# A change to a kernel

A Trainium2 kernel in raw Bass. Each change is traced through the code before it is run; then its result is given, and at the end why.

## The inputs

From the reference program:

~~~python
D_MODEL = 1024
BATCH = 1
SEQ = 512
DEPTH = 2
DEC_BATCH = 8
DEC_SEQ = 8
PAST_LEN = 512
PAGE_SIZE = 128
HEAD_DIM = 64
NSA_HEADS = D_MODEL // (2 * HEAD_DIM)
NSA_KV = 2
NSA_QPG = NSA_HEADS // NSA_KV
NSA_WIDTH = NSA_HEADS * HEAD_DIM
NSA_KV_WIDTH = NSA_KV * HEAD_DIM
CMP_LEN = 32
CMP_STRIDE = 16
CMP_HIDDEN = 2 * HEAD_DIM
SEL_LEN = 64
N_SELECT = 16
WINDOW = 512
NSA_CHUNK = 64
FORCE_SCORE = 1e9
RWKV_HEADS = D_MODEL // (2 * HEAD_DIM)
RWKV_WIDTH = RWKV_HEADS * HEAD_DIM
DECAY_LORA = 64
AAA_LORA = 64
GATE_LORA = 128
RWKV_PROJ = 3 * RWKV_WIDTH + DECAY_LORA + AAA_LORA + GATE_LORA
NSA_PROJ = NSA_WIDTH + 6 * NSA_KV_WIDTH + 3 * NSA_HEADS
EVEN_PROJ = NSA_PROJ + RWKV_PROJ
MIX_WIDTH = NSA_WIDTH + RWKV_WIDTH
CONV_WIDTH = D_MODEL
CONV_K = 3
D_FF = ((8 * D_MODEL // 3 + 255) // 256) * 256
FFN_CONV_K = 3
NUM_BUCKETS = 32
MAX_DISTANCE = 128
N_EVEN = (DEPTH + 1) // 2
N_ODD = DEPTH // 2
RMS_EPS = 1e-6
GN_EPS = 64e-5
~~~

The reference program's inputs, by name, type and shape:

~~~text
x_prompt: float32 [1, 512, 1024]
x_sample: float32 [8, 8, 1024]
cache_cmp_kv: float32 [40, 1, 128, 2, 2, 64]
cache_slc_kv: float32 [40, 1, 128, 2, 2, 64]
cache_win_kv: float32 [8, 1, 512, 2, 2, 64]
state_rwkv_wkv: float32 [8, 1, 8, 64, 64]
state_rwkv_shift: float32 [8, 1, 1792]
state_conv: float32 [8, 1, 2, 1024]
state_ffn_conv: float32 [8, 2, 2, 2816]
page_table: int32 [8, 4]
norm_mix: float32 [2, 1024]
norm_ffn: float32 [2, 1024]
rel_bias: float32 [32, 8]
w_in_even: float32 [1, 1024, 3096]
w_out_even: float32 [1, 1024, 1024]
q_norm: float32 [1, 64]
k_norm: float32 [1, 3, 64]
phi_pe: float32 [1, 2, 32, 64]
phi_w1: float32 [1, 2, 32, 64, 128]
phi_w2: float32 [1, 2, 128, 64]
rwkv_mu: float32 [1, 1792]
rwkv_w0: float32 [1, 512]
rwkv_w2: float32 [1, 64, 512]
rwkv_a0: float32 [1, 512]
rwkv_a2: float32 [1, 64, 512]
rwkv_g2: float32 [1, 128, 512]
rwkv_kk: float32 [1, 512]
rwkv_ka: float32 [1, 512]
rwkv_rk: float32 [1, 8, 64]
rwkv_ln_w: float32 [1, 512]
rwkv_ln_b: float32 [1, 512]
w_in_odd: float32 [1, 1024, 3072]
conv_w: float32 [1, 3, 1024]
w_out_odd: float32 [1, 1024, 1024]
ffn_up: float32 [2, 1024, 5632]
ffn_conv: float32 [2, 3, 2816]
ffn_down: float32 [2, 2816, 1024]
~~~

## The kernel

This version passes the check below. Parts that the changes do not touch are left out, as marked.

~~~python
import concourse.bass as bass
from concourse import mybir
import numpy as np
import math
from contextlib import ExitStack
F32 = mybir.dt.float32
F32R = mybir.dt.float32r
I32 = mybir.dt.int32
ALU = mybir.AluOpType
ACT = mybir.ActivationFunctionType
AX = mybir.AxisListType
D = 1024
KT = D // 128
TP = 512
NB, TS = 8, 8
NS = NB * TS
T = TP + NS
HT = T // 2
TPAD = 640
DFF = 2816
FT = DFF // 128
HD = 64
NH = 8
# ... lines 24 to 27 left out
EPS = 1e-6
# ... lines 29 to 33 left out
NBK = 32
RVL = 1168
RV0 = 638
BTW = 1040
V_MIX, V_FFN, V_CONV, V_MU, V_W0, V_A0, V_KK, V_KA, V_RK, V_LNW, V_LNB, V_ROWS = 0, 16, 32, 56, 70, 74, 78, 82, 86, 90, 94, 98
def tables():
# ... lines 40 to 65 left out
    return dict(onehot=onehot, masked=masked, masks=masks, keep=keep, seqmask=seq, headones=head, headsum=hsum,
                headback=hback, ident2=eye[:, :64] + eye[:, 64:], center=eye - head / 64,
                ident=eye, flip=eye[::-1].copy(), wmask=wmask)
class Chain:
    def __init__(self, sem):
        self.sem, self.n, self.loop = sem, 0, None
# ... lines 72 to 87 left out
def build(nc, a, o, k):
# ... lines 89 to 91 left out
    def at(name, shape, dt, offset):
        names[0] += 1
        return nc.alloc_sbuf_tensor_at(f"{name}_{names[0]}", shape, dt, offset=offset)
# ... lines 95 to 101 left out
    def sem(name):
        if name not in sems:
            sems[name] = nc.alloc_semaphore(name)
        return sems[name]
# ... lines 106 to 111 left out
    with ctx:
# ... lines 113 to 116 left out
        xT = fixed("xT", [128, KT, T])
        ident = fixed("ident", [128, 128])
        ones = fixed("ones", [128, 128])
        vec = fixed("vec", [128, V_ROWS])
        ffnw = fixed("ffnw", [128, 2, 3, FT])
        convst = fixed("convst", [128, NB, 2, KT])
        ffnst = fixed("ffnst", [128, 2, NB, 2, FT])
# ... lines 124 to 126 left out
        R = base[0]
        END = nc.sbuf_usable_end
        class Region:
            def __init__(self, start):
                self.at = start + (-start) % 32
            def take(self, name, shape, dt=F32):
                size = 4 * int(np.prod(shape[1:]))
                t = at(name, shape, dt, self.at)
                self.at += size + (-size) % 32
                assert self.at <= END, (name, self.at - END)
                return t
        ps = ctx.enter_context(nc.psum_tensor("ps", [128, 8, 512], F32))
        rv_dram = nc.dram_tensor("rv", (NH, RVL), F32, kind="Internal").ap()
        gate_dram = nc.dram_tensor("gates", (NS, 24), F32, kind="Internal").ap()
# ... lines 141 to 154 left out
        st_nsa = stage(5, KT, 256, lambda s: cols(w_in, 0, KT, 256 * s, 256))
# ... lines 156 to 185 left out
        banks_free = [sem("banks_free_low"), sem("banks_free_high")]
# ... lines 187 to 195 left out
        def split_hi(act, st, p, q, m):
            g = st["base"] + p * m + q
            slot = (st["base"] + q) % 2
            act.wait_ge(w_loaded[slot], slot_count(st, p, q, m))
            if st["base"] + q >= 2:
                act.wait_ge(slab_done, g - 1)
            act.activation(slab_view(whi[slot], st), slab_view(raw[slot], st), ACT.Copy).then_inc(w_hi_ready, 1)
        def split_lo(pool, st, p, q, m):
            g = st["base"] + p * m + q
            slot = (st["base"] + q) % 2
            pool.wait_ge(w_hi_ready, g + 1)
            pool.tensor_tensor(slab_view(wlo[slot], st), slab_view(raw[slot], st),
                               slab_view(whi[slot], st).bitcast(F32), ALU.subtract).then_inc(w_lo_ready, 1)
        def follow(g):
            st = stage_at(g)
            return None if st is None else (st, 0, g - st["base"], st_period(st))
        def st_period(st):
            return 12 if st is st_odd else 16
        def loads_after(sp, g):
            for x in (g, g + 1):
                f = follow(x)
                if f is not None:
                    load_slab(sp, *f)
        def wait_banks(pe, st, p, q, m):
            pe.wait_ge(banks_free[q % 2], st["before"][q % 2] + q // 2 + 1 + p * (m // 2))
        def products(pe, st, p, q, m, bank, xs, xhi, xlo, ready=None, between=None):
# ... lines 222 to 226 left out
            for j in range(W // 128):
                if between is not None and j == 1:
                    between(pe)
                for t in range(st["kts"]):
                    if ready is not None and j == 0:
                        ready(pe, t)
                    c = t * W + j * 128
                    for n, (w, x) in enumerate(((whi, xhi), (whi, xlo), (wlo, xhi))):
                        for half in range(2):
                            last = pe.matmul(ps[:, bank + 2 * j + half, 0:HT], w[slot][:, c:c + 128],
# ... lines 237 to 258 stand in the diff
                return t
            pat = {3: "p a b -> p (a b)", 4: "p a b c -> p (a b c)", 5: "p a b c d -> p (a b c d)"}[n]
# ... lines 261 to 408 stand in the diff
        dr = Region(R)
        hhi_d, hlo_d = dr.take("h_hi", [128, KT, T], F32R), dr.take("h_lo", [128, KT, T], F32R)
        G0 = dr.at
        ghi_d, glo_d = dr.take("g_hi", [128, 12, T], F32R), dr.take("g_lo", [128, 12, T], F32R)
# ... lines 413 to 416 left out
        std_d = dr.take("std", [128, T])
        rstd_d = dr.take("rstd", [128, EW])
        rstd2_d = dr.take("rstd_sq", [128, EW])
        assert dr.at <= TOP - 4 * T * 3
        mr = Region(G0)
        mhi_d, mlo_d = mr.take("m_hi", [128, KT, T], F32R), mr.take("m_lo", [128, KT, T], F32R)
# ... lines 423 to 427 left out
        def residual(st, hhi, hlo, gain=None, first=None):
# ... lines 429 to 437 left out
            def scalar(act):
                if first:
                    first["act"](act)
                for g in range(1, n + 2):
# ... lines 442 to 445 left out
                    if gain is not None and g >= 2:
                        for f in range(J * (g - 2), J * (g - 1)):
                            act.wait_ge(x_done, s0 + f + 1)
                            act.activation(hhi_d[:, f, :], xT[:, f, :], ACT.Copy, scale=vec[:, gain + f:gain + f + 1]).then_inc(u_hi, 1)
                        for f in range(J * (g - 2), J * (g - 1)):
                            if s0 + f >= 2:
                                act.wait_ge(sq_added, s0 + f - 1)
                            act.activation(sq_slot[f % 2][:, :], xT[:, f, :], ACT.Square).then_inc(sq_set, 1)
            def gpsimd(pool):
                for g in range(1, n + 2):
# ... lines 456 to 459 left out
                    if gain is not None and g >= 2:
                        for f in range(J * (g - 2), J * (g - 1)):
                            pool.wait_ge(sq_set, s0 + f + 1)
                            if f == 0:
                                if n0:
                                    pool.wait_ge(ms_ps, n0)
                                pool.tensor_copy(sq_sum[:, :], sq_slot[0][:, :]).then_inc(sq_added, 1)
                            else:
                                pool.wait_ge(sq_added, s0 + f)
                                pool.tensor_tensor(sq_sum[:, :], sq_sum[:, :], sq_slot[f % 2][:, :], ALU.add).then_inc(sq_added, 1)
# ... lines 470 to 502 left out
        def rms_statistic(squared):
            n = rms_count[0]
            rms_count[0] += 1
            def ready(pe, t):
                pe.wait_ge(u_lo, 8 * n + t + 1)
# ... lines 508 to 514 left out
            def act_part(act):
                act.wait_ge(ms_taken, n + 1)
                act.activation(std_d[:, :], std_d[:, :], ACT.Sqrt).then_inc(rms_std, 1)
            def dve_part(dve):
                dve.wait_ge(ms_ps, n + 1)
                dve.tensor_scalar(std_d[:, :].rearrange("p (a t) -> p a t", a=2), ps[:, 6:8, 0:HT],
                                  1.0 / D, EPS, ALU.mult, ALU.add).then_inc(ms_taken, 1)
                dve.wait_ge(rms_std, n + 1)
                dve_chain(dve, dve.reciprocal(rstd_d[:, 0:TP], std_d[:, 0:TP]))
                dve_chain(dve, dve.reciprocal(in_y(rstd_d), std_d[:, TP:T].rearrange("p (b t) -> p b t", b=NB)))
                if squared:
                    dve_chain(dve, dve.tensor_tensor(rstd2_d[:, 0:YW], rstd_d[:, 0:YW], rstd_d[:, 0:YW], ALU.mult))
# ... lines 527 to 542 left out
        def ffn_up(l, st, f0, rms, pads=False):
            ext, y, gf, hhi, hlo, ghi, glo, rstd = ext_d, y_d, gf_d, hhi_d, hlo_d, ghi_d, glo_d, rstd_d
# ... lines 545 to 609 left out
            def ready(pe, t):
                pe.wait_ge(g_lo_ready, t0 + t + 1)
# ... lines 612 to 620 left out
        def conv_in(rms):
            hhi, hlo, mhi, mlo, cg, ext, y, gf, rstd, rstd2 = hhi_d, hlo_d, mhi_d, mlo_d, cg_d, ext_d, y_d, gf_d, rstd_d, rstd2_d
# ... lines 623 to 654 left out
            def scalar(act):
                for i, h in HALVES:
                    b0 = 4 * ((3 * h) % 2)
# ... lines 658 to 707 left out
            def ready(pe, t):
                pe.wait_ge(g_lo_ready, t0 + t + 1)
# ... lines 710 to 732 left out
                def _(sp):
                    for part in parts:
                        part["sync"](sp)
                @block.scalar
                def _(act):
                    for part in parts:
                        part["act"](act)
                @block.gpsimd
                def _(pool):
                    for part in parts:
                        part["pool"](pool)
                @block.tensor
                def _(pe):
                    for part in parts:
                        part["pe"](pe)
                @block.vector
                def _(dve):
                    for part in parts:
                        part["dve"](dve)
        def store_all():
            reg = Region(R)
# ... lines 754 to 757 left out
            with nc.Block() as block:
                @block.tensor
                def _(pe):
                    for n, (src, r, _) in enumerate(new_states):
                        if n >= 4:
                            pe.wait_ge(st_ev, n - 3)
                        pe.transpose(ps[0:r, n % 4, 0:128], src, ident[:, :]).then_inc(st_t, 1)
                    for n in range(10):
                        t, c = n // 2, n % 2
                        w = 128 if t < 4 else NS
                        if n >= 4:
                            pe.wait_ge(yt_ev, n - 3)
                        for q in range(4):
                            last = pe.transpose(ps[0:w, 4 + n % 4, 128 * q:128 * q + 128],
                                                xT[:, 4 * c + q, 128 * t:128 * t + w], ident[:, :])
                        last.then_inc(yt_t, 1)
                @block.scalar
                def _(act):
                    for n, (src, r, _) in enumerate(new_states):
                        act.wait_ge(st_t, n + 1)
                        act.copy(bufs[n][0:r, :], ps[0:r, n % 4, 0:128]).then_inc(st_ev, 1)
                @block.vector
                def _(dve):
                    for n in range(10):
                        t, c = n // 2, n % 2
                        w = 128 if t < 4 else NS
                        dve.wait_ge(yt_t, n + 1)
                        dve.tensor_copy(yt[0:w, t, 512 * c:512 * c + 512], ps[0:w, 4 + n % 4, :]).then_inc(yt_ev, 1)
                @block.sync
                def _(sp):
                    def states(lo, hi):
                        for n in range(lo, min(hi, len(new_states))):
                            sp.wait_ge(st_ev, n + 1)
                            for a0, a1, dst in new_states[n][2]:
                                sp.dma_start(dst, bufs[n][a0:a1, :]).then_inc(st_out_sem, 16)
# ... lines 793 to 799 left out
                    sp.dma_start(o["y_sample"].rearrange("b t d -> (b t) d"), yt[0:NS, 4, :]).then_inc(y_out, 16)
                    states(12, len(new_states))
                    sp.wait_ge(y_out, 80)
                    sp.wait_ge(st_out_sem, stores[0])
        def even_mixer():
            reg = Region(R)
# ... lines 806 to 820 stand in the diff
                pe.wait_ge(w_lo_ready, g + 1)
# ... lines 822 to 830 stand in the diff
                last.then_inc(slab_done, 1)
            def take_tok(dve, st, p, q, m, c0):
                g = st["base"] + p * m + q
                W, b = st["width"], 4 * (q % 2)
# ... lines 835 to 837 left out
                dve.tensor_copy(zq[:, 4, bass.ds(c0, W)], ps[:, b + 2, 0:W]).then_inc(banks_free[q % 2], 1)
            w_slots = nc.sbuf_base + (-nc.sbuf_base) % 64
            RAW0, WHI0, WHI1, WLO0, WLO1 = (w_slots + 4 * SLAB * n for n in (0, 2, 3, 4, 5))
            assert st_gate["base"] == 5 and st_rw["base"] == 6
            r = Region(E0)
# ... lines 843 to 849 left out
            EQ = r.at
# ... lines 851 to 854 left out
            TB = r.at
            KTc = r.take("segT", [128, 2, 8, 290])
            S = [r.take("seg", [128, 16, 256]), at("seg", [128, 16, 256], F32, RAW0)]
# ... lines 858 to 862 left out
            rm = Region(MIX + 4 * 4 * T + 8192)
            flip = rm.take("flip", [128, 128])
            pt = rm.take("pt", [1, 32], I32)
            assert rm.at <= MIX + 4 * KT * T
            rm = Region(MIX)
            hid = rm.take("hid", [128, 2, 288])
            kcn = rm.take("kcn", [128, 3, 128])
            pe_rows = rm.take("pe_rows", [16, 2, 128])
            gains = rm.take("gains", [128, 3, HD])
            w2 = rm.take("phi_w2", [128, 2, HD])
            gain_c = rm.take("gain_c", [128, HD])
            peT = rm.take("peT", [128, 2, 16])
            relb = rm.take("rel_bias", [NBK, NH])
            pe_bias = rm.take("pe_bias", [128, 2])
            kcs = rm.take("kcs", [128, 3, 2])
            assert rm.at <= MIX + 4 * 4 * T
            r = Region(TB)
            onehot, masked = r.take("onehot", [NBK, RVL]), r.take("masked", [NH, RVL])
            r = Region(TB)
            qsq = r.take("q_sq", [128, 5, 8, HD])
# ... lines 883 to 888 stand in the diff
            ev_d, ev_a = sem("segT_dve"), sem("segT_act")
            hid_done, hid_ready, c_done, peb_ps, peb_ready, kc_ready, kc_t = (sem(x) for x in (
                "hid_done", "hid_ready", "c_done", "peb_ps", "peb_ready", "kc_ready", "kc_t"))
            n_pool = a["cache_cmp_kv"].shape[0]
# ... lines 893 to 897 left out
            gate_out, gate_in, slc_out, rel_in = sem("gate_out"), sem("gate_in"), sem("slc_out"), sem("rel_in")
            rv_ps, rv_sb, rv_out = sem("rv_ps"), sem("rv_ready"), sem("rv_out")
            raw_out = sem("raw_out")
            rows_of = (128, 128, 32)
            def load_pages(sp, st):
                for b in range(16):
                    page = sp.value_load(pt[0:1, 16 * st + b:16 * st + b + 1], min_val=0, max_val=n_pool - 1)
                    src = a["cache_cmp_kv"][bass.ds(page, 1), 0].rearrange("o (m j) k g d -> (o m) j (k g d)", j=16)
                    sp.dma_start(S[st][8 * b:8 * b + 8, :, :], src).then_inc(s_in[st], 16)
            def regroup(copy, eng, n, g, done):
                kv, st = n // 3, n % 3
                rws = rows_of[st]
                if st < 2:
                    eng.wait_ge(s_in[st], 256)
                    src = S[st][0:rws, :, 128 * kv + 64 * g:128 * kv + 64 * g + 64]
                else:
                    eng.wait_ge(s2_in[kv], 16)
                    src = S2[kv][:, :, 64 * g:64 * g + 64]
                if n >= 1:
                    eng.wait_ge(seg_t, 4 * n - 2 + 2 * g)
                copy(segr[0:rws, g, :, :], src).then_inc(done, 1)
# ... lines 919 to 927 left out
            def head_squares(act, gi):
                z, sq, nh, s0 = head_view(gi)
                act.wait_ge(zq_taken, (2, 4, 5)[gi])
                if gi == 0:
                    act.wait_ge(rv_sb, 4)
                if gi == 2:
                    act.wait_ge(n_ms, 2)
                act.activation(sq[:, :, :, :], z, ACT.Square).then_inc(n_sq, 1)
            def head_root(act, gi):
                z, sq, nh, s0 = head_view(gi)
                act.wait_ge(n_ms, gi + 1)
                act.activation(rs[:, :, s0:s0 + nh], rs[:, :, s0:s0 + nh], ACT.Sqrt).then_inc(n_std, 1)
            def head_sums(dve, gi):
                z, sq, nh, s0 = head_view(gi)
                dve.wait_ge(n_sq, gi + 1)
                dve_chain(dve, dve.tensor_reduce(rs[:, :, s0:s0 + nh], sq[:, :, :, :], AX.X, ALU.add))
                dve.tensor_scalar(rs[:, :, s0:s0 + nh], rs[:, :, s0:s0 + nh], 1.0 / HD, EPS, ALU.mult, ALU.add).then_inc(n_ms, 1)
            def head_scale(dve, gi):
                z, sq, nh, s0 = head_view(gi)
                dve.wait_ge(n_std, gi + 1)
                dve_chain(dve, dve.reciprocal(rs[:, :, s0:s0 + nh], rs[:, :, s0:s0 + nh]))
                if gi == 0:
                    dve_chain(dve, dve.tensor_scalar(rs[:, :, 0:8], rs[:, :, 0:8], HD ** -0.5, None, ALU.mult))
                dve_chain(dve, dve.tensor_tensor(z, z, rs[:, :, s0:s0 + nh].rearrange("p t (h o) -> p t h o", o=1).to_broadcast([128, 5, nh, HD]), ALU.mult))
                gb = gains[:, gi, :].rearrange("p (a b d) -> p a b d", a=1, b=1).to_broadcast([128, 5, nh, HD])
                if gi == 0:
                    qn = qsq[:, :, :, :].rearrange("p t (h g) d -> p t h g d", g=2)
                    for g in range(2):
                        last = dve.tensor_tensor(qn[:, :, :, g, :], z[:, :, 4 * g:4 * g + 4, :], gb[:, :, 0:4, :], ALU.mult)
# ... lines 957 to 976 stand in the diff
                    bcast(gains[:, 1, :], a["k_norm"], HD, HD)
                    bcast(gains[:, 2, :], a["k_norm"], 2 * HD, HD)
                    load_slab(sp, st_nsa, 0, 3, 2)
# ... lines 980 to 984 left out
                    load_slab(sp, st_nsa, 0, 4, 2)
                    load_slab(sp, st_gate, 0, 0, 2)
                    sp.wait_ge(rv_sb, 4)
                    sp.dma_start(rv_dram, rv[:, :]).then_inc(rv_out, 16)
                    sp.wait_ge(zq_taken, 3)
                    kv_out(sp, 512, o["cmp_p"][0, 0], o["cmp_s"][:, 0].rearrange("b t k g d -> b t (k g d)"), raw_out)
                    sp.wait_ge(w_lo_ready, 6)
                    load_pages(sp, 1)
# ... lines 993 to 1033 stand in the diff
                        dve.nop().then_inc(zq_taken, 1)
                    def bias_rows(n):
                        dve.wait_ge(rv_ps, n + 1)
                        dve.tensor_tensor(rv[:, RC * n:RC * n + RC], ps[0:NH, 3 + 4 * (n % 2), 0:RC], masked[:, RC * n:RC * n + RC], ALU.add).then_inc(rv_sb, 1)
                    taken(st_nsa, 0, 0, 0)
                    dve.wait_ge(rel_in, 48)
                    bias_rows(0)
                    bias_rows(1)
                    taken(st_nsa, 0, 1, 256)
# ... lines 1043 to 1045 left out
                    taken(st_nsa, 1, 0, 512)
                    dve.wait_ge(n_in, 64)
                    head_scale(dve, 0)
                    taken(st_nsa, 1, 1, 768)
# ... lines 1050 to 1053 left out
            with nc.Block() as block:
                @block.sync
                def _(sp):
                    sp.wait_ge(raw_out, 16 * 9)
                    for kv in range(2):
                        src = o["cmp_p"][0, 0, :, kv].rearrange("(m j) g d -> m j (g d)", j=16)
                        sp.dma_start(S2[kv][:, :, :], src).then_inc(s2_in[kv], 16)
                    sp.wait_ge(g_sig, 1)
                    sp.dma_start(gate_dram, gp[0:NS, 4, :]).then_inc(gate_out, 16)
                    sp.wait_ge(gate_out, 16)
                    for grp in range(4):
                        for s2 in range(2):
                            src = bass.AP(gate_dram.tensor, (2 * grp + s2) * TS * 24, [[3, NH], [24, TS], [1, 3]])
                            sp.dma_start(gs[64 * s2:64 * s2 + 64, grp, :], src).then_inc(gate_in, 16)
# ... lines 1068 to 1071 left out
                def _(pe):
                    pe.wait_ge(c_in, 80)
                    for kv in range(2):
                        pe.transpose(ps[:, 7, 16 * kv:16 * kv + 16], pe_rows[:, kv, :], ident[0:16, 0:16]).then_inc(peb_ps, 1)
# ... lines 1076 to 1095 left out
                    def segments(n):
                        rws = rows_of[n % 3]
                        for u in range(4):
# ... lines 1099 to 1109 left out
                            for jj in range(4):
                                src = segr[0:rws, gg, 2 * (j0 + jj):2 * (j0 + jj) + 2, :].rearrange("p j d -> p (j d)")
# ... lines 1112 to 1218 left out
                def _(dve):
# ... lines 1220 to 1245 left out
                    for n in range(6):
# ... lines 1247 to 1250 left out
                        if n == 3:
# ... lines 1252 to 1259 left out
                            def scaled(rr, lo, hi):
                                nn = hi - lo
                                out = kcn[0:rr, lo:hi, :].rearrange("p n (g d) -> p (n g) d", g=2)
                                src = ps[0:rr, 6, 128 * lo:128 * hi].rearrange("p (n d) -> p n d", d=HD)
                                fac = kcs[0:rr, lo:hi, :].rearrange("p n (g o) -> p (n g) o", o=1).to_broadcast([rr, 2 * nn, HD])
                                dve_chain(dve, dve.tensor_tensor(out, src, fac, ALU.mult))
                                gn = gain_c[0:rr, :].rearrange("p (o d) -> p o d", o=1).to_broadcast([rr, 2 * nn, HD])
                                return dve.tensor_tensor(out, out, gn, ALU.mult)
# ... lines 1268 to 1271 left out
                        if n == 4:
# ... lines 1273 to 1275 left out
                            for g in range(2):
                                src = kcT[64 * g:64 * g + 64, 256:288]
# ... lines 1278 to 1281 left out
                    for n in range(2):
                        dve.wait_ge(q_ev, 5 + n)
                        for g in range(2):
                            for half in range(2):
                                rows = slice(64 * half, 64 * half + 64)
# ... lines 1287 to 1581 left out
                def _(pool):
                    split_lo(pool, *follow(st_rw["base"]))
# ... lines 1584 to 1698 left out
                def _(pool):
                    with pool.Fori(0, 3) as i:
                        split_lo(pool, st_rw, i, 1, 2)
                        split_lo(pool, st_rw, i, 2, 2)
                    split_lo(pool, *follow(st_rw["base"] + 7))
                @block.tensor
                def _(pe):
                    pe.wait_ge(sh_in, 16)
                    pe.transpose(ps[:, 4, 0:NB * RT], sh_rows[:, :], ident[0:NB * RT, 0:NB * RT]).then_inc(sh_t, 1)
                    for i in range(3):
                        for q in range(2):
                            if i == 0 and q == 1:
                                pe.wait_ge(sh_ev, 1)
                            products(pe, st_rw, i, q, 2, 4 * q, 0, hhi, hlo)
                    products(pe, st_rw, 3, 0, 2, 0, 0, hhi, hlo)
# ... lines 1714 to 1768 left out
                def _(sp):
                    sp.dma_start(w2[0:64, :], a["rwkv_w2"][0]).then_inc(k_in, 16)
                    sp.dma_start(w2[64:128, :], a["rwkv_a2"][0]).then_inc(k_in, 16)
                    sp.dma_start(hones[:, :], k["headones"]).then_inc(k_in, 16)
                    sp.dma_start(keep[:, :], k["keep"]).then_inc(k_in, 16)
                    sp.dma_start(hsum[:, :, :], k["headsum"]).then_inc(k_in, 16)
                    sp.dma_start(hback[:, :, :], k["headback"]).then_inc(k_in, 16)
                    sp.dma_start(eye2[:, :], k["ident2"]).then_inc(k_in, 16)
                    sp.wait_ge(k_in, 112)
# ... lines 1778 to 1961 left out
            with nc.Block() as block:
# ... lines 1963 to 2343 left out
                def _(dve):
# ... lines 2345 to 2350 left out
                    def sample():
# ... lines 2352 to 2374 left out
                        for c in G4:
                            b = 2 * (c % 2)
                            S = S0n[:, :, c, :]
# ... lines 2378 to 2506 left out
~~~

## The check

Each version is built for the chip and then run in the instruction-level simulator with its race detector on. The run must end, and the outputs must be finite and agree with the reference within bounds. A version can fail by a data race, a semaphore race, a deadlock, NaN or inf, wrong values, a read of memory that it has not written, or a refusal by the build. The simulator fills memory that was never written with NaN and refuses most reads of bytes that still belong to an earlier tile.

## Change 1, to the kernel above

~~~diff
--- before.py
+++ after.py
@@ -237,22 +237,7 @@
                                              x[:, xs + t, half * HT:(half + 1) * HT],
                                              start=(t == 0 and n == 0), stop=(t == st["kts"] - 1 and n == 2))
             last.then_inc(slab_done, 1)
-        tmp = Region(R)
-        xin = tmp.take("xin", [128, 5, D])
-        rows = [tmp.take("rows_vec", [V_ROWS, 128]), tmp.take("rows_f0", [66, 128]), tmp.take("rows_f1", [66, 128]),
-                tmp.take("rows_conv", [128, 128])]
-        rows_st = [[tmp.take(f"rows_st{l}{n}", [88, 128]) for n in range(4)] for l in range(2)]
-        x_in, x_tiles = sem("x_in"), sem("x_tiles")
-        small_in, small_t = sem("small_in"), sem("small_t")
-        start_ev, small_ev = sem("start_ev"), sem("small_ev")
-        consts_in = sem("consts_in")
         dve_chain, act_chain, pool_chain = Chain(sem("dve_chain")), Chain(sem("act_chain")), Chain(sem("pool_chain"))
-        ones_set = sem("ones_set")
-        jobs = [(rows[0], V_ROWS, vec[:, :]), (rows[1], 66, ffnw[:, 0, :, :]), (rows[2], 66, ffnw[:, 1, :, :]),
-                (rows[3], 128, convst[:, :, :, :])]
-        for l in range(2):
-            for n in range(4):
-                jobs.append((rows_st[l][n], 88, ffnst[:, l, 2 * n:2 * n + 2, :, :]))
         def flat(t):
             n = len(t.shape)
             if n == 2:
@@ -261,148 +246,11 @@
             return t.rearrange(pat)
         ext_ready, conv_done, gate_ready = sem("ext_ready"), sem("conv_done"), sem("gate_ready")
         g_f, g_hi_ready, g_lo_ready = sem("g_f"), sem("g_hi_ready"), sem("g_lo_ready")
-        with nc.Block() as block:
-            @block.sync
-            def _(sp):
-                sp.dma_start(ident[:, :], k["ident"]).then_inc(consts_in, 16)
-                for t in range(4):
-                    sp.dma_start(xin[:, t, :], a["x_prompt"][0, 128 * t:128 * t + 128, :]).then_inc(x_in, 16)
-                sp.dma_start(xin[0:NS, 4, :], a["x_sample"].rearrange("b t d -> (b t) d")).then_inc(x_in, 16)
-                loads_after(sp, 0)
-                def row_load(dst, src):
-                    sp.dma_start(dst, src).then_inc(small_in, 16)
-                v = rows[0]
-                row_load(v[V_MIX:V_MIX + 16, :], a["norm_mix"].rearrange("l (c p) -> (l c) p", p=128))
-                row_load(v[V_FFN:V_FFN + 16, :], a["norm_ffn"].rearrange("l (c p) -> (l c) p", p=128))
-                row_load(v[V_CONV:V_CONV + 24, :], a["conv_w"][0].rearrange("k (c p) -> (k c) p", p=128))
-                row_load(v[V_MU:V_MU + 14, :], a["rwkv_mu"].rearrange("l (c p) -> (l c) p", p=128))
-                for at_, name in ((V_W0, "rwkv_w0"), (V_A0, "rwkv_a0"), (V_KK, "rwkv_kk"), (V_KA, "rwkv_ka")):
-                    row_load(v[at_:at_ + 4, :], a[name].rearrange("l (c p) -> (l c) p", p=128))
-                row_load(v[V_RK:V_RK + 4, :], a["rwkv_rk"][0].rearrange("(c h) d -> c (h d)", h=2))
-                row_load(v[V_LNW:V_LNW + 4, :], a["rwkv_ln_w"].rearrange("l (c p) -> (l c) p", p=128))
-                row_load(v[V_LNB:V_LNB + 4, :], a["rwkv_ln_b"].rearrange("l (c p) -> (l c) p", p=128))
-                for l in range(2):
-                    row_load(rows[1 + l][:, :], a["ffn_conv"][l].rearrange("k (c p) -> (k c) p", p=128))
-                row_load(rows[3][:, :], a["state_conv"][:, 0].rearrange("b k (c p) -> (b k c) p", p=128))
-                for l in range(2):
-                    for n in range(4):
-                        for h in range(2):
-                            row_load(rows_st[l][n][44 * h:44 * h + 44, :],
-                                     a["state_ffn_conv"][2 * n + h, l].rearrange("k (c p) -> (k c) p", p=128))
-            @block.vector
-            def _(dve):
-                dve.memset(ones[:, :], 1.0).then_inc(ones_set, 1)
-                for s in banks_free:
-                    dve.nop().then_inc(s, 1)
-                for s in (ext_ready, conv_done, gate_ready, g_f, g_hi_ready, g_lo_ready):
-                    dve.nop().then_inc(s, 2)
-                for n in range(10):
-                    dve.wait_ge(x_tiles, n + 1)
-                    t, c = n // 2, n % 2
-                    w = 128 if t < 4 else NS
-                    dve.tensor_copy(xT[:, 4 * c:4 * c + 4, 128 * t:128 * t + w],
-                                    ps[:, n % 4, :].rearrange("p (c t) -> p c t", c=4)[:, :, 0:w]).then_inc(start_ev, 1)
-            @block.scalar
-            def _(act):
-                split_hi(act, *follow(0))
-                for n, (src, r, dst) in enumerate(jobs):
-                    act.wait_ge(small_t, n + 1)
-                    act.copy(flat(dst), ps[:, 4 + n % 4, 0:r]).then_inc(small_ev, 1)
-            @block.gpsimd
-            def _(pool):
-                split_lo(pool, *follow(0))
-            @block.tensor
-            def _(pe):
-                pe.wait_ge(consts_in, 16)
-                pe.wait_ge(x_in, 80)
-                for n in range(10):
-                    t, c = n // 2, n % 2
-                    w = 128 if t < 4 else NS
-                    if n >= 4:
-                        pe.wait_ge(start_ev, n - 3)
-                    for q in range(4):
-                        last = pe.transpose(ps[:, n % 4, 128 * q:128 * q + w],
-                                            xin[0:w, t, (4 * c + q) * 128:(4 * c + q + 1) * 128], ident[0:w, 0:w])
-                    last.then_inc(x_tiles, 1)
-                pe.wait_ge(small_in, 16 * (11 + 2 + 1 + 16))
-                for n, (src, r, dst) in enumerate(jobs):
-                    if n >= 4:
-                        pe.wait_ge(small_ev, n - 3)
-                    pe.transpose(ps[:, 4 + n % 4, 0:r], src[:, :], ident[0:r, 0:r]).then_inc(small_t, 1)
-        sq_ready, sq_used, ms_ready = sem("sq_ready"), sem("sq_used"), sem("ms_ready")
-        std_ready, h_f, h_hi_ready, h_lo_ready, ms_used = sem("std_ready"), sem("h_f"), sem("h_hi_ready"), sem("h_lo_ready"), sem("ms_used")
-        norms = [0]
         TOP = END - END % 32
         sq_sum = at("sq_sum", [128, T], F32, TOP - 4 * T)
         sq_slot = [at("sq_slot", [128, T], F32, TOP - 4 * T * (2 + n)) for n in range(2)]
         x_done, sq_set, sq_added = sem("x_done"), sem("sq_set"), sem("sq_added")
-        h_lo_dve = sem("h_lo_dve")
-        DVE_LO = (2, 5)
         squares = [0]
-        def norm(gain, hhi, hlo, region, summed=True):
-            reg = Region(region)
-            sq = None if summed else reg.take("sq", [128, 2, T])
-            hf = reg.take("hf", [128, 3, T])
-            std = reg.take("std", [128, T])
-            rstd = reg.take("rstd", [128, T])
-            i0 = norms[0]
-            norms[0] += 1
-            b0, n_pool, n_dve = 8 * i0, (KT - len(DVE_LO)) * i0, len(DVE_LO) * i0
-            def lo_ready(eng, c):
-                if c in DVE_LO:
-                    eng.wait_ge(h_lo_dve, n_dve + DVE_LO.index(c) + 1)
-                else:
-                    eng.wait_ge(h_lo_ready, n_pool + sum(x not in DVE_LO for x in range(c + 1)))
-            def act_part(act):
-                if not summed:
-                    for c in range(KT):
-                        if c >= 2:
-                            act.wait_ge(sq_used, c - 1)
-                        act.activation(sq[:, c % 2, :], xT[:, c, :], ACT.Square).then_inc(sq_ready, 1)
-                act.wait_ge(ms_used, i0 + 1)
-                act.activation(std[:, :], std[:, :], ACT.Sqrt).then_inc(std_ready, 1)
-                for c in range(KT):
-                    act.wait_ge(h_f, b0 + c + 1)
-                    act.copy(hhi[:, c, 0:T], hf[:, c % 3, :]).then_inc(h_hi_ready, 1)
-            def pe_part(pe):
-                if summed:
-                    pe.wait_ge(sq_added, 8 * squares[0])
-                    for half in range(2):
-                        last = pe.matmul(ps[:, half, 0:HT], ones[:, :], sq_sum[:, half * HT:(half + 1) * HT], start=True, stop=True)
-                    last.then_inc(ms_ready, 1)
-                    return
-                for c in range(KT):
-                    pe.wait_ge(sq_ready, c + 1)
-                    for half in range(2):
-                        last = pe.matmul(ps[:, half, 0:HT], ones[:, :], sq[:, c % 2, half * HT:(half + 1) * HT],
-                                         start=(c == 0), stop=(c == KT - 1))
-                    last.then_inc(sq_used, 1)
-                pe.nop().then_inc(ms_ready, 1)
-            def dve_part(dve):
-                if not summed:
-                    dve.wait_ge(sq_used, KT)
-                dve.wait_ge(ms_ready, i0 + 1)
-                dve.tensor_scalar(std[:, :].rearrange("p (a t) -> p a t", a=2), ps[:, 0:2, 0:HT],
-                                  1.0 / D, EPS, ALU.mult, ALU.add).then_inc(ms_used, 1)
-                dve.wait_ge(std_ready, i0 + 1)
-                dve_chain(dve, dve.reciprocal(rstd[:, :], std[:, :]))
-                for c in range(KT + 1):
-                    if c < KT:
-                        if c >= 3:
-                            lo_ready(dve, c - 3)
-                        dve.scalar_tensor_tensor(hf[:, c % 3, :], xT[:, c, :], vec[:, gain + c:gain + c + 1], rstd[:, :],
-                                                 ALU.mult, ALU.mult).then_inc(h_f, 1)
-                    if c - 1 in DVE_LO:
-                        dve.wait_ge(h_hi_ready, b0 + c)
-                        dve.tensor_tensor(hlo[:, c - 1, 0:T], hf[:, (c - 1) % 3, :], hhi[:, c - 1, 0:T].bitcast(F32),
-                                          ALU.subtract).then_inc(h_lo_dve, 1)
-            def pool_part(pool):
-                for c in range(KT):
-                    if c not in DVE_LO:
-                        pool.wait_ge(h_hi_ready, b0 + c + 1)
-                        pool.tensor_tensor(hlo[:, c, 0:T], hf[:, c % 3, :], hhi[:, c, 0:T].bitcast(F32),
-                                           ALU.subtract).then_inc(h_lo_ready, 1)
-            return dict(act=act_part, pe=pe_part, dve=dve_part, pool=pool_part, ready=lo_ready)
         EW = 2 + TP + NB * (TS + 2)
         YW = EW - 2
         H1 = TP - HT
@@ -806,15 +654,10 @@
             hhi, hlo = reg.take("h_hi", [128, KT, TPAD], F32R), reg.take("h_lo", [128, KT, TPAD], F32R)
             MIX = reg.at
             mixf = reg.take("mixf", [128, KT, T])
+            ZQ = reg.at
             zq = reg.take("zq", [128, 5, W_NSA])
             E0 = reg.at
-            pad_zero = sem("pad_zero")
-            with nc.Block() as block:
-                @block.vector
-                def _(dve):
-                    dve.memset(hhi[:, :, T:TPAD].bitcast(F32), 0.0).then_inc(pad_zero, 1)
-                    dve.memset(hlo[:, :, T:TPAD].bitcast(F32), 0.0).then_inc(pad_zero, 1)
-            def products_tok(pe, st, p, q, m, ready=None):
+            def products_tok(pe, st, p, q, m, before=None):
                 g = st["base"] + p * m + q
                 slot = (st["base"] + q) % 2
                 wait_banks(pe, st, p, q, m)
@@ -822,9 +665,9 @@
                 W = st["width"]
                 for tok in range(5):
                     out = ps[:, 4 * (q % 2) + tok // 2, 256 * (tok % 2):256 * (tok % 2) + W]
+                    if before is not None:
+                        before(tok)
                     for t in range(KT):
-                        if ready is not None and tok == 0:
-                            ready(pe, t)
                         for n, (w, x) in enumerate(((whi, hhi), (whi, hlo), (wlo, hhi))):
                             last = pe.matmul(out, x[:, t, 128 * tok:128 * tok + 128], w[slot][:, t * W:t * W + W],
                                              start=(t == 0 and n == 0), stop=(t == KT - 1 and n == 2))
@@ -883,6 +726,32 @@
             rv = r.take("rv_sb", [NH, RVL])
             ksq = r.take("k_sq", [128, 5, 2, HD])
             assert r.at <= TB + 4 * 2 * 8 * 290
+            XIN0 = TB + 4 * 2 * 8 * 290
+            xin = [at("x_in", [128, D], F32, XIN0 + 4 * D * n) for n in range(4)] + [at("x_in", [128, D], F32, EQ)]
+            xs = [at("x_scaled", [128, D], F32, ZQ + 4 * D * n) for n in range(5)]
+            xsq = at("x_square", [128, D], F32, ZQ + 4 * D * 5)
+            hf = [at("hf", [128, 4, 128], F32, MIX + 4 * 4 * T + 2048 * n) for n in range(4)]
+            rm = Region(MIX)
+            gain_row, gain0 = rm.take("gain_row", [KT, 128]), rm.take("gain_mix", [128, KT])
+            xss, xrs = rm.take("x_sum_sq", [128, 5]), rm.take("x_rstd", [128, 5])
+            assert rm.at <= MIX + 2304
+            row_at = [EQ + 4 * D + 512 * n for n in range(8)] + [E0 + 512 * n for n in range(4)]
+            rows = [at("rows_vec", [V_ROWS, 128], F32, row_at[0]), at("rows_f0", [66, 128], F32, row_at[1]),
+                    at("rows_f1", [66, 128], F32, row_at[2]), at("rows_conv", [128, 128], F32, row_at[3])]
+            rows_st = [[at(f"rows_st{l}{n}", [88, 128], F32, row_at[4 + 4 * l + n]) for n in range(4)] for l in range(2)]
+            jobs = [(rows[0], V_ROWS, vec[:, :]), (rows[1], 66, ffnw[:, 0, :, :]), (rows[2], 66, ffnw[:, 1, :, :]),
+                    (rows[3], 128, convst[:, :, :, :])]
+            for l in range(2):
+                for n in range(4):
+                    jobs.append((rows_st[l][n], 88, ffnst[:, l, 2 * n:2 * n + 2, :, :]))
+            widths = (128, 128, 128, 128, NS)
+            job_place = lambda n: ps[:, (3, 7)[(n // 4) % 2], 128 * (n % 4):128 * (n % 4) + jobs[n][1]]
+            x_in = [sem(f"x_in{t}") for t in range(5)]
+            ident_in, gain_in, gain_ps, gain_sb, cleared = (sem(x) for x in ("ident_in", "gain_in", "gain_ps", "gain_sb", "cleared"))
+            xt_ps, xt_sb, ss_ready, ss_taken, std_ready, rs_ready, xs_ready = (sem(x) for x in (
+                "xt_ps", "xt_sb", "x_sq_ready", "x_sq_taken", "x_std_ready", "x_rstd_ready", "x_scaled_ready"))
+            hx_ps, hf_ready, h_hi_ready, h_lo_ready = sem("hx_ps"), sem("hf_ready"), sem("h_hi_ready"), sem("h_lo_ready")
+            small_in, small_t, small_ev = sem("small_in"), sem("small_t"), sem("small_ev")
             RC = RVL // 4
             heads = ((0, 8, 0, 0), (768, 2, 8, 1), (1024, 2, 10, 2))
             c_in, s_in, s2_in, seg_t, w1_in = sem("c_in"), [sem("seg_in0"), sem("seg_in1")], [sem("seg_prompt0"), sem("seg_prompt1")], sem("seg_t"), sem("w1_in")
@@ -957,20 +826,46 @@
                     last.then_inc(n_done, 1)
                 else:
                     dve.tensor_tensor(z, z, gb, ALU.mult).then_inc(n_done, 1)
-            nrm = norm(V_MIX, hhi, hlo, MIX, summed=False)
             with nc.Block() as block:
                 @block.sync
                 def _(sp):
+                    sp.dma_start(ident[:, :], k["ident"]).then_inc(ident_in, 16)
+                    for t in range(4):
+                        sp.dma_start(xin[t][:, :], a["x_prompt"][0, 128 * t:128 * t + 128, :]).then_inc(x_in[t], 16)
+                    sp.dma_start(xin[4][0:NS, :], a["x_sample"].rearrange("b t d -> (b t) d")).then_inc(x_in[4], 16)
+                    sp.dma_start(gain_row[:, :], a["norm_mix"][0].rearrange("(c p) -> c p", p=128)).then_inc(gain_in, 16)
+                    loads_after(sp, 0)
                     sp.dma_start(pt[:, :], a["page_table"].rearrange("(o b) n -> o (b n)", o=1)).then_inc(pt_in, 16)
                     sp.dma_start(onehot[:, :], k["onehot"]).then_inc(rel_in, 16)
                     sp.dma_start(masked[:, :], k["masked"]).then_inc(rel_in, 16)
+                    sp.dma_start(relb[:, :], a["rel_bias"]).then_inc(rel_in, 16)
                     sp.dma_start(flip[:, :], k["flip"]).then_inc(n_in, 16)
                     load_slab(sp, st_nsa, 0, 2, 2)
+                    def row_load(dst, src):
+                        sp.dma_start(dst, src).then_inc(small_in, 16)
+                    v = rows[0]
+                    row_load(v[V_MIX:V_MIX + 16, :], a["norm_mix"].rearrange("l (c p) -> (l c) p", p=128))
+                    row_load(v[V_FFN:V_FFN + 16, :], a["norm_ffn"].rearrange("l (c p) -> (l c) p", p=128))
+                    row_load(v[V_CONV:V_CONV + 24, :], a["conv_w"][0].rearrange("k (c p) -> (k c) p", p=128))
+                    row_load(v[V_MU:V_MU + 14, :], a["rwkv_mu"].rearrange("l (c p) -> (l c) p", p=128))
+                    for at_, name in ((V_W0, "rwkv_w0"), (V_A0, "rwkv_a0"), (V_KK, "rwkv_kk"), (V_KA, "rwkv_ka")):
+                        row_load(v[at_:at_ + 4, :], a[name].rearrange("l (c p) -> (l c) p", p=128))
+                    row_load(v[V_RK:V_RK + 4, :], a["rwkv_rk"][0].rearrange("(c h) d -> c (h d)", h=2))
+                    row_load(v[V_LNW:V_LNW + 4, :], a["rwkv_ln_w"].rearrange("l (c p) -> (l c) p", p=128))
+                    row_load(v[V_LNB:V_LNB + 4, :], a["rwkv_ln_b"].rearrange("l (c p) -> (l c) p", p=128))
+                    for l in range(2):
+                        row_load(rows[1 + l][:, :], a["ffn_conv"][l].rearrange("k (c p) -> (k c) p", p=128))
+                    row_load(rows[3][:, :], a["state_conv"][:, 0].rearrange("b k (c p) -> (b k c) p", p=128))
+                    for l in range(2):
+                        for n in range(4):
+                            for h in range(2):
+                                row_load(rows_st[l][n][44 * h:44 * h + 44, :],
+                                         a["state_ffn_conv"][2 * n + h, l].rearrange("k (c p) -> (k c) p", p=128))
                     sp.wait_ge(pt_in, 16)
+                    sp.wait_ge(xs_ready, 5)
+                    sp.wait_ge(xt_ps, 10)
                     load_pages(sp, 0)
-                    sp.wait_ge(h_lo_ready, KT - len(DVE_LO))
-                    sp.wait_ge(h_lo_dve, len(DVE_LO))
-                    sp.dma_start(relb[:, :], a["rel_bias"]).then_inc(rel_in, 16)
+                    sp.wait_ge(h_lo_ready, 10)
                     def bcast(dst, src, off, n):
                         sp.dma_start(dst, bass.AP(src.tensor, off, [[0, 128], [1, n]])).then_inc(n_in, 16)
                     bcast(gains[:, 0, :], a["q_norm"], 0, HD)
@@ -993,41 +888,142 @@
                     sp.wait_ge(rv_out, 16)
                 @block.scalar
                 def _(act):
-                    nrm["act"](act)
+                    act.wait_ge(cleared, 1)
+                    for t in range(5):
+                        w = widths[t]
+                        act.wait_ge(x_in[t], 16)
+                        if t >= 1:
+                            act.wait_ge(ss_ready, t)
+                        act.activation(xsq[0:w, :], xin[t][0:w, :], ACT.Square, accum_out=xss[0:w, t:t + 1]).then_inc(ss_ready, 1)
+                    split_hi(act, *follow(0))
+                    act.wait_ge(ss_taken, 1)
+                    act.activation(xss[:, :], xss[:, :], ACT.Sqrt).then_inc(std_ready, 1)
+                    def scaled(t):
+                        w = widths[t]
+                        act.activation(xs[t][0:w, :], xin[t][0:w, :], ACT.Copy, scale=xrs[0:w, t:t + 1]).then_inc(xs_ready, 1)
+                    def high(n):
+                        t, c, w = n // 2, n % 2, widths[n // 2]
+                        act.wait_ge(hf_ready, n + 1)
+                        act.copy(hhi[:, 4 * c:4 * c + 4, 128 * t:128 * t + w], hf[n % 4][:, :, 0:w]).then_inc(h_hi_ready, 1)
+                    act.wait_ge(rs_ready, 1)
+                    scaled(0)
+                    scaled(1)
+                    for n in range(10):
+                        high(n)
+                        if n % 2 == 1 and n // 2 + 2 < 5:
+                            scaled(n // 2 + 2)
                     for g in range(1, 4):
                         split_hi(act, *follow(g))
                     head_squares(act, 0)
                     head_root(act, 0)
-                    for g in range(4, 6):
-                        split_hi(act, *follow(g))
+                    def tables_taken(lo, hi):
+                        for n in range(lo, hi):
+                            act.wait_ge(small_t, n + 1)
+                            act.copy(flat(jobs[n][2]), job_place(n)).then_inc(small_ev, 1)
+                    split_hi(act, *follow(4))
+                    tables_taken(0, 8)
+                    split_hi(act, *follow(5))
+                    tables_taken(8, 12)
                     head_squares(act, 1)
                     head_root(act, 1)
                 @block.gpsimd
                 def _(pool):
-                    nrm["pool"](pool)
-                    for g in range(1, 6):
+                    for g in range(6):
                         split_lo(pool, *follow(g))
                 @block.tensor
                 def _(pe):
-                    nrm["pe"](pe)
+                    pe.wait_ge(ident_in, 16)
+                    def halves_of(n, src, done):
+                        t, c, w = n // 2, n % 2, widths[n // 2]
+                        for q in range(4):
+                            last = pe.transpose(ps[:, 4 + n % 4, 128 * q:128 * q + w], src[t][0:w, (4 * c + q) * 128:(4 * c + q + 1) * 128], ident[0:w, 0:w])
+                        last.then_inc(done, 1)
+                    for n in range(10):
+                        if n % 2 == 0:
+                            pe.wait_ge(x_in[n // 2], 16)
+                        if n >= 4:
+                            pe.wait_ge(xt_sb, n - 3)
+                        halves_of(n, xin, xt_ps)
+                    pe.wait_ge(gain_in, 16)
+                    pe.transpose(ps[:, 3, 0:KT], gain_row[:, :], ident[0:KT, 0:KT]).then_inc(gain_ps, 1)
+                    def scaled_tile(t):
+                        pe.wait_ge(xs_ready, t + 1)
+                        for n in (2 * t, 2 * t + 1):
+                            if n < 2:
+                                pe.wait_ge(xt_sb, 9 + n)
+                            elif n < 4:
+                                pe.wait_ge(xt_sb, 10)
+                            else:
+                                pe.wait_ge(hf_ready, n - 3)
+                            halves_of(n, xs, hx_ps)
+                    def token_tile(tok):
+                        if tok == 0:
+                            scaled_tile(0)
+                        if tok < 4:
+                            scaled_tile(tok + 1)
+                        pe.wait_ge(h_lo_ready, 2 * tok + 2)
+                    def table_rows(lo, hi):
+                        pe.wait_ge(small_in, 16 * (11 + 2 + 1 + 16))
+                        for n in range(lo, hi):
+                            if n >= 8:
+                                pe.wait_ge(small_ev, n - 7)
+                            pe.transpose(job_place(n), jobs[n][0][:, :], ident[0:jobs[n][1], 0:jobs[n][1]]).then_inc(small_t, 1)
                     def bias_rows(n):
                         pe.wait_ge(rel_in, 48)
                         if n >= 2:
                             pe.wait_ge(rv_sb, n - 1)
                         pe.matmul(ps[0:NH, 3 + 4 * (n % 2), 0:RC], relb[:, :], onehot[:, RC * n:RC * n + RC], start=True, stop=True).then_inc(rv_ps, 1)
-                    products_tok(pe, st_nsa, 0, 0, 2, nrm["ready"])
+                    products_tok(pe, st_nsa, 0, 0, 2, token_tile)
                     bias_rows(0)
                     bias_rows(1)
                     products_tok(pe, st_nsa, 0, 1, 2)
                     bias_rows(2)
                     bias_rows(3)
                     products_tok(pe, st_nsa, 1, 0, 2)
+                    pe.wait_ge(rv_sb, 4)
+                    table_rows(0, 8)
                     products_tok(pe, st_nsa, 1, 1, 2)
+                    table_rows(8, 12)
                     products_tok(pe, st_nsa, 2, 0, 2)
                     products_tok(pe, st_gate, 0, 0, 2)
                 @block.vector
                 def _(dve):
-                    nrm["dve"](dve)
+                    dve.memset(xss[:, :], 1.0).then_inc(cleared, 1)
+                    dve.memset(hhi[:, :, T:TPAD].bitcast(F32), 0.0)
+                    dve.memset(hlo[:, :, T:TPAD].bitcast(F32), 0.0)
+                    dve.memset(ones[:, :], 1.0)
+                    for s in banks_free:
+                        dve.nop().then_inc(s, 1)
+                    for s in (ext_ready, conv_done, gate_ready, g_f, g_hi_ready, g_lo_ready):
+                        dve.nop().then_inc(s, 2)
+                    for n in range(10):
+                        t, c, w = n // 2, n % 2, widths[n // 2]
+                        dve.wait_ge(xt_ps, n + 1)
+                        dve.tensor_copy(xT[:, 4 * c:4 * c + 4, 128 * t:128 * t + w],
+                                        ps[:, 4 + n % 4, :].rearrange("p (c t) -> p c t", c=4)[:, :, 0:w]).then_inc(xt_sb, 1)
+                    dve.wait_ge(ss_ready, 5)
+                    dve.tensor_scalar(xss[:, :], xss[:, :], 1.0 / D, EPS, ALU.mult, ALU.add).then_inc(ss_taken, 1)
+                    dve.wait_ge(gain_ps, 1)
+                    dve.tensor_copy(gain0[:, :], ps[:, 3, 0:KT]).then_inc(gain_sb, 1)
+                    dve.wait_ge(std_ready, 1)
+                    dve.reciprocal(xrs[:, :], xss[:, :]).then_inc(rs_ready, 1)
+                    dve.wait_ge(gain_sb, 1)
+                    def low(n):
+                        t, c, w = n // 2, n % 2, widths[n // 2]
+                        dve.wait_ge(h_hi_ready, n + 1)
+                        dve.tensor_tensor(hlo[:, 4 * c:4 * c + 4, 128 * t:128 * t + w], hf[n % 4][:, :, 0:w],
+                                          hhi[:, 4 * c:4 * c + 4, 128 * t:128 * t + w].bitcast(F32), ALU.subtract).then_inc(h_lo_ready, 1)
+                    for n in range(11):
+                        if n < 10:
+                            c, w = n % 2, widths[n // 2]
+                            dve.wait_ge(hx_ps, n + 1)
+                            if n >= 4:
+                                dve.wait_ge(h_lo_ready, n - 3)
+                            gain_c4 = gain0[:, 4 * c:4 * c + 4].rearrange("p (c o) -> p c o", o=1).to_broadcast([128, 4, w])
+                            dve.tensor_tensor(hf[n % 4][:, :, 0:w], ps[:, 4 + n % 4, :].rearrange("p (c t) -> p c t", c=4)[:, :, 0:w],
+                                              gain_c4, ALU.mult).then_inc(hf_ready, 1)
+                        if n >= 1:
+                            low(n - 1)
                     def taken(st, p, q, c0):
                         take_tok(dve, st, p, q, 2, c0)
                         dve.wait_ge(banks_free[q % 2], st["before"][q % 2] + q // 2 + 2 + p)
~~~

### Trace

1. The hunks in diff order.
 - Setup: drops the start block (xin, rows, jobs, `x_tiles`, `small_*`, banks 0-7) and `norm`.
 - `even_mixer` head: adds `ZQ`, drops the pad block.
 - `products_tok`: `ready` per k-tile becomes `before(tok)`.
 - Buffers: places x_in, x_scaled, x_square, hf, gain rows and table rows over mixer regions; adds semaphores; puts jobs in banks 3 and 7.
 - Sync: x, gain and table loads move in, relb loads early, and `load_pages(sp, 0)` gets new waits.
 - Act, Pool, PE, DVE: tile-wise transpose, norm and split, with tables later.

2. Bytes. mixf is 4·8·576 = 18432, so ZQ = MIX+18432. W_NSA (NSA_PROJ) is 512+768+24 = 1304, so zq is 26080 bytes. The five xs use 20480 and xsq ends at 24576, inside zq. hf starts at MIX+9216 and four of 2048 end at 17408, exactly where flip starts. gain_row, gain0, xss and xrs take 512+32+32+32 = 608, under hid, which is used later. relb lies at 2304+1536+1024+768+512+256+128 = MIX+6528, below hf, so its early load touches nothing new.

3. xin[0..3] cover TB+18560 for 16384 bytes, beside onehot, masked and rv and under S[0]. Can `load_pages(sp, 0)` overwrite xin too early? Its readers are the squares, `scaled` and the PE transposes. `sp.wait_ge(xs_ready, 5)` follows both ACT uses in queue order and `xt_ps, 10` covers the PE. Closed.

4. Rows and xin[4]. xin[4] takes EQ to EQ+4096, eight rows EQ+4096 to EQ+8192, four rows E0 to E0+2048. The contents of E0..TB are left out, as is the place of `rs`, so an overlap there cannot be decided. The row DMAs number 11+2+1+16 = 30, matching the wait for 480. Every job source has its declared rows filled (66 = 3·22, 88 = 2·44, 98 by the V_ offsets).

5. Statistics. DVE sets xss to 1.0 and signals `cleared`; ACT waits, then writes one accumulator column per tile. For t = 4 only 64 rows are written, and rows 64-127 keep 1.0, so Sqrt and reciprocal read defined bytes. `ss_ready` 5, `ss_taken`, `std_ready` and `rs_ready` order the four in-place steps. xsq reuse waits `ss_ready, t`. Finite and ordered.

6. First transposes. n uses bank 4+n%4; n = 4 waits `xt_sb` 1, n = 9 waits 6, which is the copy of n = 5. DVE writes xT from that bank. Gain goes to bank 3, read under `gain_ps`, then `gain_sb` guards gain0. PE next writes bank 3 in `bias_rows(0)`, after h_lo_ready 10, which comes later on DVE. Closed.

7. Scaled tiles. n = 0 reuses bank 4 under `xt_sb` 9 (copy n = 8); n = 1 bank 5 under 10; n = 2 and 3 under 10; n = 4 under `hf_ready` 1; n = 9 under 6, the hf of n = 5. hf[n%4] reuse at n = 4 waits `h_lo_ready` 1; low(0) itself waited for ACT's `high(0)`, so both readers are done. Products of the first slab use banks 0-2 meanwhile.

8. Does the tile pipeline deadlock? PE tok 0 emits hx 0-3, then waits h_lo 2. DVE at n = 2 runs low(1), needing hx 3 and high(1); both are available after scaled(0), scaled(1). tok 1 emits hx 4,5, needing xs_ready 3, which ACT gives after high(1). It waits h_lo 4, given by low(3) in DVE's n = 4 pass, which has hx 5. tok 3 emits hx 8,9 and waits 8, low(7) at n = 8. tok 4 emits none and waits 10, low(9) at n = 10. No cycle. `wait_banks` needs 1, given by the DVE nops; w_lo_ready 1 needs `split_hi` 0, which ACT issues after the squares.

9. Pad columns 576-639 of hhi and hlo are cleared by DVE with no increment, then read by PE at tok 4. PE waits `h_lo_ready` 10, from a much later DVE instruction on a queue the Trainium skill calls strict FIFO with a drain per operation. Rows 64-127 of token tile 4 are therefore zeros, not NaN. Closed.

10. zq over xs: DVE takes slab 0 after `slab_done`, which follows every PE transpose of xs; xsq was written before `ss_ready` 5. Closed.

11. Tables. `table_rows(0, 8)` writes jobs 0-3 to bank 3 and 4-7 to bank 7, each with its own `small_t`. ACT copies job 0 after `small_t` 1. Is PE's job 1 write in bank 3 ordered against that read? The columns are disjoint (0-97 against 128-193), so no byte is shared, but nothing orders the two on the bank. The Trainium skill's PSUM page calls simultaneous access to one bank and quadrant a collision, whatever the columns.

12. When do they meet? ACT comes to the copies only after `split_hi` 4, which waits `slab_done` 3. PE issues its eight transposes right after that same slab (with `rv_sb` 4 and the row loads long satisfied). The split covers 8·256 elements, about 1.9 µs, so the transposes are mostly finished before the first copy. Jobs 8-11 follow the same way: `split_hi` 5 waits `slab_done` 4, then PE transposes four. Reuse waits `small_ev` 1..4 for n = 8..11, the same columns. A hazard of the bank exists without certain overlap; a detector that goes by bytes sees none.

13. Cycle through tables? ACT `tables_taken(0, 8)` needs PE past slab 2, whose weights were split at g = 2. PE slab 3 uses g = 3, already split. `split_hi` 5 needs slab 3 done; PE does not wait for ACT before it. Slab 4 needs split 4, done earlier. DVE's `n_in` 64 is flip plus three gains. Closed.

14. Deferred consumers. vec, ffnw, convst and ffnst are now filled near this block's end; the only early use was the mix gain, now gain0. `ones` is set in the same block and not read in its printed lines. Operands: the hf multiply has one PSUM input; `flat` is kept.

15. Weighing. Waits, counts and the visible overlays close. The riskiest new access is the shared bank 3/7 tables, whose bytes are disjoint and whose reuse is closed by `pe.wait_ge(small_ev, n - 7)`; the bank-level overlap is the remaining doubt, with the unseen E0 and EQ contents behind it. The forecast is a pass, with a PSUM bank conflict as the main alternative.

Verdict before the run: it passes the check (chance of passing: 66 in 100).

### Result

The version failed with a data race.

~~~text
PsumBankConflict: PSUM bank conflict (core 0): Activation READ(ps) and the earlier PE WRITE(ps) both use PSUM bank 3, partitions 0-31, and nothing orders them: the earlier instruction is PE instruction #449 and engine Activation is only synchronized with PE instructions through #446.
Prior Instruction I-1302 :  PE Matmult out=[dt.float32@ps_set+1920:[[4096, 128], [1, 128]]] in=[dt.float32@ident_8_56_set:[[128, 128], [1, 128]], dt.float32@rows_conv_110_158_set:[[128, 128], [1, 128]]] start_tensor_calc=True stop_tensor_calc=True is_transpose=True tile_size=(128, 128) tile_position=(0, 0)  update:S[small_t]++1
Current Instruction I-761 : ACT TensorCopy wait:S[small_t]>=1 out=[dt.float32@vec_10_58_set:[[98, 128], [1, 98]]] in=[dt.float32@ps_set+1536:[[4096, 128], [1, 98]]]  update:S[small_ev]++1
~~~

## Trying a fix

Step 11 found it: Activation's `small_t` 1 covers PE #446 (job 0), not #449 (job 3), in bank 3. Readers must wait for their bank's fourth transpose. `small_ev` n - 7 repeats the slip: job 8 may write bank 3 while jobs 1-3 are read; it needs 4.

~~~diff
--- before.py
+++ after.py
@@ -919,5 +919,5 @@
                     def tables_taken(lo, hi):
                         for n in range(lo, hi):
-                            act.wait_ge(small_t, n + 1)
+                            act.wait_ge(small_t, 4 * (n // 4) + 4)
                             act.copy(flat(jobs[n][2]), job_place(n)).then_inc(small_ev, 1)
                     split_hi(act, *follow(4))
@@ -967,5 +967,5 @@
                         for n in range(lo, hi):
                             if n >= 8:
-                                pe.wait_ge(small_ev, n - 7)
+                                pe.wait_ge(small_ev, 4 * (n // 4) - 4)
                             pe.transpose(job_place(n), jobs[n][0][:, :], ident[0:jobs[n][1], 0:jobs[n][1]]).then_inc(small_t, 1)
                     def bias_rows(n):
~~~

Copies now wait for counts 4, 8 and 12, so PE has finished the bank being read. Jobs 8-11 wait for count 4, when bank 3 is drained. PE issues jobs 0-7 without waiting on `small_ev`, and the copies that supply count 4 need only slab 2 done, so no cycle forms. The bias rows already leave both banks under `rv_sb` 4. The left-out contents at E0 and EQ, and later blocks not yet reached, remain the risk. Chance of passing: 83 in 100.

The patched version passed the check.

The run confirms that the two waits together remove the conflict; the new `small_ev` count was not tested alone, and the patched version was not run on a chip. The patch cures the fault. It gives up copying a job while later jobs of its bank are transposed, and starting job 8 after one copy. "need only slab 2 done" is false: count 4 also needs `small_t` 4, and `split_hi` 4 its loaded slab.

## Why change 1 failed

The deciding rule is the PSUM page's in the Trainium skill: two engines on one bank and quadrant at once collide, whatever the address. The start block had kept to it with one job per bank, `ps[:, 4 + n % 4, 0:r]`, so a count per job was also a count per bank, for the copy and for the reuse under `n - 3`. `job_place` broke that equality.

On a chip an actual overlap raises `PSUM_COLLISION` and mostly corrupts the read, so the missing order is a real hazard; whether the two would overlap in time was not measured.

The trace in hindsight. The forecast was wrong at step 12. Step 11 found the pair and cited the collision rule, "whatever the columns". Step 12 then dismissed it: "a detector that goes by bytes sees none". Nothing printed before the run says that the detector goes by bytes, and the message shows that it goes by bank and partitions. Step 12 also used a time estimate for `split_hi` where only a semaphore orders two engines; `split_hi` 4 waits on slab 2, not on the transposes.

Step 12 was also wrong to let reuse rest on "the same columns": `small_ev` 1 at job 8 leaves ACT's copies of jobs 1 to 3 unordered with PE's write. The patched version waits for 4. Step 15 repeated the error by calling the reuse closed by `pe.wait_ge(small_ev, n - 7)`. Step 5 has a slip that does not bear on the failure: the reciprocal reads `xss` and writes `xrs`, so it is not an in-place step.

To carry over. When a change packs several PE outputs into one PSUM bank that another engine evacuates, check that semaphores order every read against every write of the same bank and quadrant, whatever the columns or the expected timing. Where PE issues a bank's writes without waiting for the reader between them, as here, the first read has to wait for the last of those writes, and the first rewrite for the last read.
